# A change to a kernel

A Trainium2 kernel in Tile. Each change is traced through the code before it is run; then its result is given, and at the end why.

## The inputs

From the reference program:

~~~python
D_MODEL = 1024
BATCH = 1
SEQ = 1024
DEPTH = 1
DEC_BATCH = 8
DEC_SEQ = 1
PAST_LEN = 1024
PAGE_SIZE = 128
RW_HEADS = 8
RW_HEAD_DIM = 64
RW_WIDTH = RW_HEADS * RW_HEAD_DIM
DECAY_LORA = 64
AAA_LORA = 64
GATE_LORA = 128
RW_COLS = 3 * RW_WIDTH + DECAY_LORA + AAA_LORA + GATE_LORA
RW_SPLITS = (RW_WIDTH, 2 * RW_WIDTH, 3 * RW_WIDTH, 3 * RW_WIDTH + DECAY_LORA,
             3 * RW_WIDTH + DECAY_LORA + AAA_LORA)
GN_EPS = 64e-5
SWA_HEADS = 8
SWA_KV_HEADS = 2
SWA_GROUPS = SWA_HEADS // SWA_KV_HEADS
SWA_HEAD_DIM = 64
SWA_Q = SWA_HEADS * SWA_HEAD_DIM
SWA_KV = SWA_KV_HEADS * SWA_HEAD_DIM
WINDOW = 128
BLOCK = 128
ROPE_THETA = 500000.0
ROPE_DIM = SWA_HEAD_DIM // 4
MEM_LEN = 256
MEM_HEADS = 4
MEM_HEAD_DIM = 128
MEM_WIDTH = MEM_HEADS * MEM_HEAD_DIM
N_BRANCH = 3
D_FF = 4 * D_MODEL
NORM_EPS = 1e-5
IN_COLS = RW_COLS + SWA_Q + 2 * SWA_KV + MEM_WIDTH + N_BRANCH * D_MODEL
kernel_name = 'hybrid_rwkv7_swa_sink_memxattn_decode_step'
F32 = jnp.float32
~~~

The reference program's inputs, by name, type and shape:

~~~text
x_prompt: float32 [1, 1024, 1024]
x_sample: float32 [8, 1, 1024]
state_rwkv: float32 [1, 8, 8, 64, 64]
state_rwkv_shift: float32 [1, 8, 1792]
cache_swa_k: float32 [1, 8, 128, 2, 64]
cache_swa_v: float32 [1, 8, 128, 2, 64]
cache_mem_k: float32 [1, 8, 256, 4, 128]
cache_mem_v: float32 [1, 8, 256, 4, 128]
mem_prompt: float32 [1, 256, 1024]
norm_mix: float32 [1, 1024]
w_in: float32 [1, 1024, 6144]
rw_mu: float32 [1, 1792]
rw_w0: float32 [1, 512]
rw_w2: float32 [1, 64, 512]
rw_a0: float32 [1, 512]
rw_a2: float32 [1, 64, 512]
rw_g2: float32 [1, 128, 512]
rw_k_k: float32 [1, 512]
rw_k_a: float32 [1, 512]
rw_r_k: float32 [1, 8, 64]
rw_ln_w: float32 [1, 512]
rw_ln_b: float32 [1, 512]
q_norm: float32 [1, 64]
k_norm: float32 [1, 64]
swa_sinks: float32 [1, 8]
mem_norm: float32 [1, 1024]
w_mem_kv: float32 [1, 1024, 1024]
xq_norm: float32 [1, 128]
xk_norm: float32 [1, 128]
w_br_a: float32 [1, 512, 1024]
w_br_b: float32 [1, 512, 1024]
w_br_c: float32 [1, 512, 1024]
w_out: float32 [1, 1024, 1024]
norm_ffn: float32 [1, 1024]
w_up: float32 [1, 1024, 4096]
w_down: float32 [1, 4096, 1024]
~~~

## The kernel

This version passes the check below. Parts that the changes do not touch are left out, as marked.

~~~python
from contextlib import ExitStack
import numpy as np
import concourse.bass as bass
import concourse.tile as tile
from concourse import mybir
from concourse._compat import with_exitstack
F32 = mybir.dt.float32
F32R = mybir.dt.float32r
I32 = mybir.dt.int32
AF = mybir.ActivationFunctionType
ALU = mybir.AluOpType
AX = mybir.AxisListType
PSUM = bass.MemoryType.PSUM
DRAM = bass.MemoryType.DRAM
P = 128
T = 1024
NS = 8
NT = T + NS
D = 1024
KT = D // P
GR = [(0, 384), (384, 384), (768, 264)]
TT = [(i * P, P) for i in range(8)] + [(T, NS)]
RWC = 1792
NRT = RWC // P
Q0, K0, V0, X0, G0 = 1792, 2304, 2432, 2560, 3072
CH = 64
NC_ = T // CH
NEG = -1.0e30
HALF_E = 0.3032653298563167
MAGIC = float(0x5F3759DF)
HQ = NT // 4
CHAIN = {1: 0, 6: 0, 7: 0, 4: 0, 5: 1, 3: 1, 2: 2}
# ... lines 33 to 57 left out
    rs = np.zeros((P, NT), np.float32)
# ... lines 59 to 69 left out
def segments(c0, n):
    out = []
    for g, (s, w) in enumerate(GR):
        a, b = max(c0, s), min(c0 + n, s + w)
        if a < b:
            out.append((g, a - s, a - c0, b - a))
    return out
@with_exitstack
def tile_step(ctx, tc, I, O):
    nc = tc.nc
    V, A, G, PE, SY = nc.vector, nc.scalar, nc.gpsimd, nc.tensor, nc.sync
    cnt = [0]
    def mk(pool, tag, shape, dt=F32, bufs=1):
        cnt[0] += 1
        return pool.tile(list(shape), dt, name=f"{tag}_{cnt[0]}", tag=tag, bufs=bufs)
    cp = ctx.enter_context(tc.tile_pool(name="cp", bufs=1, reuse_waits="tile"))
    ring = ctx.enter_context(tc.tile_pool(name="ring", bufs=1, reuse_waits="tile"))
    hp_, pm_ = ExitStack(), ExitStack()
    hp = hp_.enter_context(tc.tile_pool(name="h", bufs=1, side="right", reuse_waits="tile"))
    pm = pm_.enter_context(tc.tile_pool(name="pm", bufs=1, space=PSUM))
    dr = ctx.enter_context(tc.tile_pool(name="dr", bufs=1, space=DRAM))
    def mm_bank(shape=(P, 512)):
        return mk(pm, "mm", shape, bufs=3)
    def sm_bank(shape=(P, 512)):
        return mk(pm, "sm", shape, bufs=3)
    def cp_bank(shape=(P, 512)):
        return mk(pm, "cp", shape, bufs=2)
    def copy(eng, out, in_):
        if eng is A:
            A.activation(out, in_, AF.Copy)
        else:
            eng.tensor_copy(out, in_)
    def rsqrt(v, y, t):
        V.tensor_scalar(y.bitcast(I32), v.bitcast(I32), 1, None, op0=ALU.logical_shift_right)
        V.tensor_scalar(y.bitcast(I32), y.bitcast(I32), -1.0, MAGIC, op0=ALU.mult, op1=ALU.add)
        for _ in range(3):
            V.tensor_tensor(t, y, y, ALU.mult)
            V.scalar_tensor_tensor(t, t, -0.5, v, ALU.mult, ALU.mult)
            V.scalar_tensor_tensor(y, t, 1.5, y, ALU.add, ALU.mult)
    def const(name, shape):
        t = mk(cp, name, shape)
        SY.dma_start(t, I[name])
        return t
# ... lines 113 to 119 left out
        at = 0
# ... lines 121 to 133 left out
    def wload(src, a, n):
        st = mk(ring, "wst", [P, a, n], F32, 2)
        SY.dma_start(st, src)
        return st
    def wpiece(src, a, n, pool=None, tag="w", hbufs=2, eng=V, st=None):
        st = wload(src, a, n) if st is None else st
        hi = mk(pool or ring, tag + "h", [P, a, n], F32R, hbufs)
        lo = mk(pool or ring, tag + "l", [P, a, n], F32R, hbufs)
        with ExitStack() as held:
            for op in (hold.pop(0) if hold else ()):
                held.enter_context(tc.issue_after(op.ins))
            A.activation(hi, st, AF.Copy)
            last_lo[:] = [eng.tensor_tensor(lo, st, hi.bitcast(F32), ALU.subtract)]
        return hi, lo
    def dense(out, ws, xs, first=True, last=True):
        n = len(ws)
        for k in range(n):
            (wh, wl), (xh, xl) = ws[k], xs[k]
            PE.matmul(out, lhsT=wh, rhs=xh, start=first and k == 0, stop=False)
            PE.matmul(out, lhsT=wh, rhs=xl, start=False, stop=False)
            end = PE.matmul(out, lhsT=wl, rhs=xh, start=False, stop=last and k == n - 1)
        return end
# ... lines 156 to 159 left out
    sp = start.enter_context(tc.tile_pool(name="start", bufs=1, reuse_waits="tile"))
    def norm_tile(pool, xt, rows, gain, on_act, put, bufs=3, fast=False):
        ss = mk(pool, "nss", [P, 3], F32, 3)
        sq, hn = mk(pool, "hsq", [P, D]), mk(pool, "hn", [P, D], F32, bufs)
# ... lines 164 to 176 left out
    def put_x(c0, n):
        def put(b, q):
            for g, off, boff, w in segments(c0, n):
                o = (slice(None), slice(4 * q, 4 * q + 4), slice(off, off + w))
                last[:] = (A.activation(h[g][0][o], b[:, :, boff:boff + w], AF.Copy),
                           V.tensor_tensor(h[g][1][o], b[:, :, boff:boff + w], h[g][0][o].bitcast(F32), ALU.subtract))
        return put
    xts, raw = [], []
# ... lines 185 to 207 left out
    def col(c):
        return pv[:, c:c + 1]
    hsel = const("c_hsel", [P, 2])
    evs = [None, None]
    def in_proj(c0, evac):
        if not hold and evs[0] is not None:
            hold.append((evs[0],))
        w = pre.pop(c0, None) or wpiece(w_in[:, :, c0:c0 + P], KT, P, eng=G)
        for g, (s, n) in enumerate(GR):
            b = mm_bank([P, n])
            dense(b, [(w[0][:, k], w[1][:, k]) for k in range(KT)], [(h[g][0][:, k], h[g][1][:, k]) for k in range(KT)])
            op = evac(g, s, n, b)
        evs[:] = evs[1], op
# ... lines 221 to 230 left out
    todo = list(range(24))
    def gates(n):
        for _ in range(min(n, len(todo))):
            i = todo.pop(0)
            def evac(g, s, w, b):
                gt = mk(hp, "gt", [P, w], F32, 2)
                op = A.activation(gt, b, AF.Tanh, scale=0.5)
                SY.dma_start(gate_d[i, :, s:s + w], gt)
                return op
            in_proj(G0 + i * P, evac)
# ... lines 241 to 248 left out
    ra = rwa.enter_context(tc.tile_pool(name="rwkva", bufs=1, reuse_waits="tile"))
    rk = rw.enter_context(tc.tile_pool(name="rwkvk", bufs=1, side="right", reuse_waits="tile"))
# ... lines 251 to 265 left out
    wh, wl = mk(ra, "lwh", [P, 2, 512], F32R), mk(ra, "lwl", [P, 512], F32R)
# ... lines 267 to 283 left out
    def rw_proj(mt, out):
        z = mk(ra, "z", [P, NT + 1])
        G.memset(z[:, 0:1], 0.0)
        def evac(g, s, n, b):
            return A.activation(z[:, 1 + s:1 + s + n], b, AF.Copy)
        in_proj(mt * P, evac)
        G.tensor_copy(zl[:, :, mt], z[:, T:T + 9])
        V.tensor_tensor(out[:, 0:T], z[:, 0:T], z[:, 1:T + 1], ALU.subtract)
        V.tensor_tensor(out[:, T:NT], shT[:, :, mt], z[:, T + 1:NT + 1], ALU.subtract)
        V.scalar_tensor_tensor(out, out, col(C_MU + mt), z[:, 1:NT + 1], ALU.mult, ALU.add)
# ... lines 294 to 296 left out
    wx = [mk(ra, f"lx{i}", [P, NT], F32R) for i in range(2)]
# ... lines 298 to 303 left out
    A.activation(sg, sg, AF.Tanh, scale=0.5)
    V.tensor_scalar(sg, sg, 0.5, 0.5, op0=ALU.mult, op1=ALU.add)
    def pair_proj(j):
        for mt in (4 + j, j, 8 + j):
            zs = mk(ra, "zso", [P, NT])
            rw_proj(mt, zs)
            SY.dma_start(zs_d[mt], zs)
    pair_proj(0)
    mem_ = ExitStack()
    sp = mem_.enter_context(tc.tile_pool(name="mem", bufs=1, side="right", reuse_waits="tile"))
    def put_mem(t):
        def put(b, q):
            o = (slice(None), slice(4 * q, 4 * q + 4), slice(t * P, t * P + P))
            A.activation(hm[0][o], b, AF.Copy)
            V.tensor_tensor(hm[1][o], b, hm[0][o].bitcast(F32), ALU.subtract)
        return put
# ... lines 320 to 360 left out
    rp = rw.enter_context(tc.tile_pool(name="rwkvb", bufs=1, side="right", reuse_waits="tile"))
    W, Q4, HN = T // 2, T // 4, NC_ // 2
    WS = W + 2 * NS
    def unit(jj, q):
# ... lines 365 to 452 left out
        def ch(t):
            return t[:, 0:W].rearrange("p (c t) -> p c t", t=CH)
# ... lines 455 to 460 left out
        BR, CK = mk(rp, "BR", [P, HN, 2, CH], F32, 2), mk(ra, "CK", [P, HN, 2, CH])
# ... lines 462 to 466 left out
        GM = mk(rp, "GM", [P, HN, 2, P], F32, 2)
# ... lines 468 to 484 left out
        CKT, UV = mk(rp, "CKT", [P, HN, P], F32, 2), mk(rp, "UV", [P, HN, P], F32, 2)
# ... lines 486 to 495 left out
        XW = mk(rp, "XW", [64, 16, 32])
        V.transpose(XW[32:64], gm[0:32, :, 32:64])
        AT = mk(ra, "AT", [P, NT])[:, :1024].rearrange("p (s t) -> p s t", t=32)
        SY.dma_start(AT, a_d[u].rearrange("m k s t -> (m k) s t").unsqueeze(0).to_broadcast([4, 32, 32, 32]))
        X = mk(rp, "X", [P, 8, 32])
# ... lines 501 to 514 left out
        XP = mk(rp, "Y", [32, 16, 32])
# ... lines 516 to 528 left out
        Y = mk(rp, "Y", [P, 4, P])
# ... lines 530 to 532 left out
        for cc in range(4):
            ST = [states[2 * jj + e] for e in range(2)]
# ... lines 535 to 569 left out
        st = mk(rp, "gst", [P, 8, 6])
# ... lines 571 to 596 left out
        st = SY.dma_start(oa_d[pr, :, t0:t0 + Q4].rearrange("j p n -> p j n"), bv[:, 0:W].rearrange("p (j n) -> p j n", j=2))
# ... lines 598 to 600 left out
    def flush(gen):
        for _ in gen:
            pass
    units = [unit(jj, q) for jj in range(2) for q in range(4)]
    FILL = [lambda: pair_proj(2), lambda: pair_proj(3)] + [lambda i=i: gates((2, 2, 2, 2, 2)[i]) for i in range(5)]
# ... lines 606 to 620 left out
    xa = ms_.enter_context(tc.tile_pool(name="xatta", bufs=1, reuse_waits="tile"))
# ... lines 622 to 626 left out
        def evac(g, s, n, b):
            A.activation(xsq[:, s:s + n], b, AF.Square)
            return A.activation(xg[:, s:s + n], b, AF.Copy, scale=col(C_XN))
# ... lines 630 to 656 left out
    xm = smp_.enter_context(tc.tile_pool(name="xsmp", bufs=1, side="right", reuse_waits="tile"))
    xp = ms_.enter_context(tc.tile_pool(name="xattb", bufs=1, side="right", reuse_waits="tile"))
    def xunit(hd, u, xh, xl, sn):
# ... lines 660 to 688 left out
        SY.dma_start(oc_d[hd, :, u * 256:u * 256 + 256], oc)
    def skewed(units, lag=(0, 1, 2)):
        live, now = [], 0
        def advance():
            for q in list(live):
                if now - q[1] in lag and next(q[0], "end") == "end":
                    live.remove(q)
        for g in units:
            live.append((g, now))
            advance()
            now += 1
        while live:
            advance()
            now += 1
# ... lines 703 to 717 left out
    def rwkv_sample():
# ... lines 719 to 726 left out
        def bk(i):
            return vec[:, i].unsqueeze(1).to_broadcast([P, 8, 64])
# ... lines 729 to 749 left out
        Y = mk(xm, "kc", [NS, 512], F32, 5)
        SY.dma_start(Y, ys_d)
        st = mk(xm, "gst", [NS, 8, 6])
        ag = mk(xm, "gag", [NS, 8, 2])
        for i in range(8):
            V.bn_stats(st[:, i], Y[:, i * 64:i * 64 + 64])
            V.bn_aggr(ag[:, i], st[:, i])
        vv = mk(xm, "gvv", [NS, 3, 8])
        V.tensor_scalar(vv[:, 0], ag[:, :, 1], 64e-5, None, op0=ALU.add)
# ... lines 759 to 771 left out
    def xunits():
        for hd in range(4):
            for u in range(4):
                yield xunit(hd, u, *heads[hd])
                side_step(smp, 1)
            gates((1, 1, 1, 1)[hd])
    def xsample():
# ... lines 779 to 789 left out
        sT = mk(xm, "sT", [P, 2, NS, 4])
        late = None
        for i in range(NS):
            qb = mk(xm, "qb", [P, 4, P], F32, 2)
            SY.dma_start(qb, xs_d[i].rearrange("(h d) -> h d", d=P).partition_broadcast(P))
            for mt in range(2):
                yield
                if late:
                    V.tensor_reduce(late[0], late[1], AX.X, ALU.add)
                kc = mk(xm, "kc", [P, 4, P], F32, 5)
                SY.dma_start(kc, I["cache_mem_k"][0, i, mt * P:(mt + 1) * P])
                G.tensor_tensor(kc, kc, qb, ALU.mult)
                late = (sT[:, mt, i], kc)
        yield
        V.tensor_reduce(late[0], late[1], AX.X, ALU.add)
        yield
        b = sm_bank([32, 2, P])
# ... lines 807 to 812 left out
        A.activation(es, b, AF.Exp, bias=sv[:, 4:5], scale=sv[:, 1:2], accum_out=sv[:, 5:6])
# ... lines 814 to 822 left out
        for i in range(NS):
            for mt in range(2):
# ... lines 825 to 831 left out
                if mt == 0:
                    V.tensor_copy(ocs[:, :, i], b)
                else:
                    V.tensor_tensor(ocs[:, :, i], ocs[:, :, i], b, ALU.add)
        SY.dma_start(oc_d[:, :, T:NT].rearrange("h p n -> p h n"), ocs)
    def both():
        r, x = rwkv_sample(), xsample()
        for _ in r:
            next(x, None)
            yield
            next(x, None)
            yield
        for _ in x:
            yield
    smp = both()
    pins = [None, None]
    def side_step(gen, n=1):
        with tc.issue_after(pins[0].ins), tc.issue_after(pins[1].ins):
            for _ in range(n):
                next(gen, None)
    skewed(xunits(), (0, 1, 2))
    ms_.close()
    ob_d = mk(dr, "ob", [4, P, NT])
    sw, swe = ExitStack(), ExitStack()
    ba = swe.enter_context(tc.tile_pool(name="swaa", bufs=1, reuse_waits="tile"))
    bp = sw.enter_context(tc.tile_pool(name="swab", bufs=1, side="right", reuse_waits="tile"))
    kf, ksq = mk(ba, "qf", [P, NT], F32, 2), mk(ba, "qsq", [P, NT])
    rc, rsn = mk(ba, "rc", [P, NT]), mk(ba, "rs", [P, NT])
    SY.dma_start(rc, I["c_rc"])
    SY.dma_start(rsn, I["c_rs"])
# ... lines 862 to 871 left out
    def rope(t):
        for hh in (0, 64):
            SY.dma_start(rot[hh:hh + 8], t[hh + 8:hh + 16])
            SY.dma_start(rot[hh + 8:hh + 16], t[hh:hh + 8])
        V.tensor_tensor(rot, rot, rsn, ALU.mult)
        V.tensor_tensor(t, t, rc, ALU.mult)
        V.tensor_tensor(t, t, rot, ALU.add)
    def head_norm(sq, ntile, post):
        sb = sm_bank([P, 9, 2])
        for i, (c0, n) in enumerate(TT[:ntile]):
            PE.matmul(sb[:n, i], lhsT=sq[:, c0:c0 + n], rhs=hsel, start=True, stop=True)
        sn = mk(bp, "sn", [P, 3, 9, 2], F32, 2)
# ... lines 884 to 891 left out
    def evac_k(g, s, n, b):
        A.activation(ksq[:, s:s + n], b, AF.Square)
        return A.activation(kf[:, s:s + n], b, AF.Copy, scale=col(C_KN))
    in_proj(K0, evac_k)
    sn = head_norm(ksq, 9, 1.0)
    for q in range(3):
        tl = TT[4 * q:4 * q + 4]
        c0, n = tl[0][0], sum(w for _, w in tl)
        b = sm_bank([P, 512])
        for i, (s, w) in enumerate(tl):
            for hh in range(2):
                PE.matmul(b[hh * 64:hh * 64 + 64, s - c0:s - c0 + w],
# ... lines 904 to 906 left out
    KH, KL = mk(bp, "KH", [P, 2, T], F32R), mk(bp, "KL", [P, 2, T], F32R)
# ... lines 908 to 916 left out
    def evac_v(g, s, n, b):
        return A.activation(vf[:, s:s + n], b, AF.Copy)
    in_proj(V0, evac_v)
    G.tensor_copy(vn, vf[:, T:NT])
    VB = mk(bp, "VB", [P, 8, 2, 2, 64], F32R)
# ... lines 922 to 940 left out
    V.tensor_copy(stail, b)
    for i, nm in enumerate(("cache_swa_k", "cache_swa_v")):
        G.dma_start(O[10 + i][0, :, P - 1].rearrange("b a d -> b (a d)"), stail[:, i])
    qs, qss = mk(bp, "qs", [P, NS, 4]), mk(bp, "qss", [P, NS, 4])
    def qtile(j):
        kv = j // 2
        qf, qsq = mk(ba, "qf", [P, NT], F32, 2), mk(ba, "qsq", [P, NT])
        def evac(g, s, n, b):
            A.activation(qsq[:, s:s + n], b, AF.Square)
            return A.activation(qf[:, s:s + n], b, AF.Copy, scale=col(C_QN))
# ... lines 951 to 953 left out
        QH = mk(bp, "QH", [P, 2, T], F32R, 2)
# ... lines 955 to 965 left out
    def qunit(j, n, QH, sn, nsn, ob):
# ... lines 967 to 969 left out
        for a in range(2):
            qc = slice(n * P, n * P + P)
            PE.matmul(b[:, a], lhsT=QH[:, a, qc], rhs=KH[:, kv, k0:k0 + 256], start=True, stop=False)
            PE.matmul(b[:, a], lhsT=QH[:, a, qc], rhs=KL[:, kv, k0:k0 + 256], start=False, stop=False)
            pins[0] = PE.matmul(b[:, a], lhsT=identr, rhs=maskr[:, min(n, 1)], start=False, stop=True)
        mx = mk(bp, "mx", [P, 5, 2], F32, 6)
        pins[1] = V.tensor_reduce(mx[:, 0], b, AX.X, ALU.max)
# ... lines 977 to 988 left out
        yield
        nk = 2 if n else 1
        b = sm_bank([P, 2, 2, P])
        for t in range(nk):
# ... lines 993 to 1008 left out
    def qunits():
        tiles = [qtile(0)]
        for j in range(4):
            if j < 3:
                tiles.append(qtile(j + 1))
            else:
                flush(smp)
                swe.close()
                ep.append(early.enter_context(tc.tile_pool(name="branch", bufs=1, reuse_waits="tile")))
                outs.append(split_out(ep[0], oc_d))
            for n in range(8):
                yield qunit(j, n, *tiles[j])
# ... lines 1021 to 1025 left out
    def ssample():
# ... lines 1027 to 1041 left out
        yield
        prod = mk(xm, "prod", [P, NS, 4])
        V.tensor_tensor(prod, qs, kn.unsqueeze(2).to_broadcast([P, NS, 4]), ALU.mult)
        sT = mk(xm, "sT2", [P, 64])
        for kv in range(2):
# ... lines 1047 to 1053 left out
        for kv in range(2):
            hr = slice(kv * 64, kv * 64 + 64)
            b = sm_bank([64, 2])
            for x, t in enumerate((prod, qss)):
                PE.matmul(b[kv * 32:kv * 32 + 32, x:x + 1], lhsT=t[hr].rearrange("p b g -> p (b g)"), rhs=ones[hr],
                          start=True, stop=True)
# ... lines 1060 to 1066 left out
        PE.transpose(b, sT, ident)
        s = mk(xm, "ss", [64, 130])
        V.tensor_scalar(s[:, 0:128], b, rw_[:, 3:4], None, op0=ALU.mult)
        V.tensor_tensor(s[:, 128:129], rw_[:, 0:1], rw_[:, 3:4], ALU.mult)
# ... lines 1071 to 1074 left out
        A.activation(s, s, AF.Exp, bias=rw_[:, 5:6], accum_out=rw_[:, 6:7])
        vt = []
        for q in range(2):
            vc = mk(xm, "kc", [P, 4, P], F32, 5)
            SY.dma_start(vc, vpast[:, 4 * q:4 * q + 4])
            vt.append(vc)
        yield
        V.reciprocal(rw_[:, 7:8], rw_[:, 6:7])
# ... lines 1083 to 1108 left out
        SY.dma_start(ob_d[:, :, T:NT].rearrange("j p n -> p j n"), obs)
    early = ExitStack()
    outs, ep = [], []
    def split_out(pool, d, x=""):
        oh, ol = [mk(pool, f"o{c}{x}", [P, 4, NT], F32R) for c in "hl"]
        for j in range(4):
            st = mk(ring, "wst", [P, NT], F32, 2)
            SY.dma_start(st, d[j])
            with tc.issue_after(pins[1].ins):
                A.activation(oh[:, j], st, AF.Copy)
                V.tensor_tensor(ol[:, j], st, oh[:, j].bitcast(F32), ALU.subtract)
        return oh, ol
    smp3 = ssample()
    skewed(qunits(), (0, 1, 2))
    flush(smp3)
    sw.close()
    smp_.close()
    br_ = ExitStack()
    mp = br_.enter_context(tc.tile_pool(name="merge", bufs=1, reuse_waits="tile"))
    tot = [mk(mp, f"tot{m}", [P, NT]) for m in range(KT)]
    gates(24)
    hp_.close()
    mg_ = ExitStack()
    mg = mg_.enter_context(tc.tile_pool(name="merged", bufs=1, side="right", reuse_waits="tile"))
    mh, ml = [mk(mg, f"m{c}", [P, KT, NT], F32R) for c in "hl"]
    for i, (d, nm, gi) in enumerate(((oc_d, "w_br_c", 16), (oa_d, "w_br_a", 0), (ob_d, "w_br_b", 8))):
        if i == 0:
            outs.append(split_out(mp, oa_d, 1))
        oh, ol = outs[i]
        wbr = I[nm][0].rearrange("(k p) n -> p k n", p=P)
        for m in range(KT):
            if i == 1 and m == 4:
                outs.append(split_out(ep[0], ob_d))
            if m % 2 == 0:
                w = wpiece(wbr[:, :, m * P:(m + 2) * P], 4, 2 * P)
            c = slice(m % 2 * P, m % 2 * P + P)
            gt = mk(mp, "gl", [P, NT], F32, 2) if i else tot[m]
            SY.dma_start(gt, gate_d[gi + m])
            for g, (s, n) in enumerate(GR):
                b = mm_bank([P, n])
                dense(b, [(w[0][:, k, c], w[1][:, k, c]) for k in range(4)],
# ... lines 1150 to 1153 left out
                if i == 2:
                    A.activation(mh[:, m, s:s + n], tot[m][:, s:s + n], AF.Copy, scale=0.5)
                    V.scalar_tensor_tensor(ml[:, m, s:s + n], tot[m][:, s:s + n], 0.5, mh[:, m, s:s + n].bitcast(F32),
                                           ALU.mult, ALU.subtract)
    br_.close()
    early.close()
    pm_.close()
    def sbuf(name, side=None):
        st = ctx.enter_context(ExitStack())
        return st, st.enter_context(tc.tile_pool(name=name, bufs=1, side=side, reuse_waits="tile"))
    pz = ctx.enter_context(tc.tile_pool(name="pz", bufs=1, space=PSUM))
    cb = [sbuf("cb0")[1], None]
    pp = sbuf("pp")[1]
    def bank(c):
        return mk(pz, f"z{c}", [P, 2, 512], bufs=1 if c else 2)
    def low(lo, x, hi):
        V.tensor_tensor(lo, x, hi.bitcast(F32), ALU.subtract)
    def parts(t):
        return t.rearrange("p (l s n) -> p l s n", l=2, s=2)
    right = {}
    def factor(key, s, i, x):
        hi, lo = mk(cb[s], f"h{i}", [P, HQ], F32R, 4), mk(cb[s], f"l{i}", [P, HQ], F32R, 4)
        A.activation(hi, x, AF.Copy)
        low(lo, x, hi)
        right[key, s, i] = hi, lo
    def sums(b11, b12, b21, b22, t1, t2, eng):
        eng.tensor_tensor(t1, b12, b11, ALU.subtract)
        eng.tensor_tensor(t2, b22, t1, ALU.subtract)
        eng.tensor_tensor(b12, b22, b12, ALU.subtract)
        return {1: b11, 5: t1, 6: t2, 2: b21, 3: b22, 7: b12, 4: b21}
    def put_all(f, put, eng):
        for i in (1, 5, 6, 2, 3, 7, 4):
            if i == 4:
                eng.tensor_tensor(f[4], f[2], f[6], ALU.subtract)
            put(i, f[i])
    x1_d = mk(dr, "x1", [KT, P, NT])
    wout = I["w_out"][0].rearrange("(k p) n -> p k n", p=P)
    wo1_, wo1 = sbuf("wo1")
    wo0_, wo0 = sbuf("wo0")
    tt = mk(wo1, "t", [P, 2, HQ])
    rb = mk(wo1, "rb", [P, 2, HQ])
    xs = [[mk(w, f"x{m}", [P, 2, HQ]) for m in range(KT)] for w in (wo0, wo1)]
    accs = [mk(w, "acc", [P, 2, HQ]) for w in (wo0, wo1)]
    def out_pass(p):
        x, acc = xs[p], accs[p]
        for m in range(KT):
            w = wpiece(wout[:, :, m * P:(m + 1) * P], KT, P)
            SY.dma_start(x[m], parts(xT_d[m])[:, :, p])
            yield last_lo[0]
            z = bank(0)
            for l in range(2):
                c = (2 * l + p) * HQ
                dense(z[:, l, :HQ], [(w[0][:, k], w[1][:, k]) for k in range(KT)],
                      [(mh[:, k, c:c + HQ], ml[:, k, c:c + HQ]) for k in range(KT)])
            V.tensor_tensor(x[m], z[:, :, :HQ], x[m], ALU.add)
            SY.dma_start(parts(x1_d[m])[:, :, p], x[m])
            if m == 0:
                A.activation(acc, x[m], AF.Square)
            else:
                sq = mk(wo0, "sq", [P, 2, HQ], F32, 1)
                A.activation(sq, x[m], AF.Square)
                V.tensor_tensor(acc, acc, sq, ALU.add)
    def second_norm(p):
        x, acc = xs[p], accs[p]
        N3 = HQ // 3
        z = bank(2)
        for i in range(6):
            PE.matmul(z[:N3, 0, i:i + 1], lhsT=acc[:, i // 3, i % 3 * N3:i % 3 * N3 + N3], rhs=ones, start=True, stop=True)
        sn = mk(wo1, "sn", [N3, 3, 6], F32, 2)
        V.tensor_scalar(sn[:, 0], z[:N3, 0, :6], 1.0 / D, 1e-5, op0=ALU.mult, op1=ALU.add)
        rsqrt(sn[:, 0], sn[:, 1], sn[:, 2])
        yield
        z = bank(2)
        for i in range(6):
            PE.matmul(z[:, i // 3, i % 3 * N3:i % 3 * N3 + N3], lhsT=sn[:, 1, i:i + 1].to_broadcast([N3, P]),
                      rhs=ident[:N3, :N3], start=True, stop=True)
        A.activation(rb, z[:, :, :HQ], AF.Copy)
        yield
        def norm(m):
            V.scalar_tensor_tensor(x[m], x[m], col(C_FN + m), rb, ALU.mult, ALU.mult)
        def blocks(k):
            return [x[m][:, l] for m in (k, k + 4) for l in range(2)]
        if p == 0:
            for k in range(4):
                norm(k)
                norm(k + 4)
                f = sums(*blocks(k), tt[:, 0], tt[:, 1], G)
                put_all(f, lambda i, v: factor(k, p, i, v), G)
                yield
        else:
            for k in range(4):
                norm(k)
                factor(k, p, 1, x[k][:, 0])
            f = []
            for k in range(4):
                norm(k + 4)
                t = ubt()
                f.append(sums(*blocks(k), t[:, 0], t[:, 1], G))
            for i in (5, 6, 3, 7, 2, 4):
                for k in range(4):
                    if i == 4:
                        G.tensor_tensor(f[k][4], f[k][2], f[k][6], ALU.subtract)
                    factor(k, p, i, f[k][i])
    for _ in out_pass(0):
        pass
    norm = second_norm(0)
    for m, op in enumerate(out_pass(1)):
        if m > 1:
            with tc.issue_after(op.ins):
                next(norm, None)
    for _ in norm:
        pass
    wo0_.close()
    mg_.close()
    u_d = mk(dr, "u", [32, P, NT])
    wup = I["w_up"][0].rearrange("(k p) n -> p k n", p=P)
    wdn = I["w_down"][0].rearrange("(k p) n -> p k n", p=P)
    cb[1] = sbuf("cb1", "right")[1]
    ub = [sbuf("ub", "right")[1]]
    pb_, pb = sbuf("pb", "right")
    up_, up = sbuf("up", "right")
    cnt_u, feeds = [0], {}
    def ubt(shape=(P, 2, HQ)):
        cnt_u[0] += 1
        return mk(ub[cnt_u[0] % len(ub)], "ub", shape, F32, 4)
    def stream(units, load, block, keys, done, slots, lead=None, after=None):
        seq = []
        for u in range(units + 1):
            for i in (1, 5, 4, 6, 2, 3, 7) if u or not lead else (1, 5, 6, 3, 7, 2):
                if i == 4 and u > 0:
                    seq.append((u - 1, 4))
                elif i != 4 and u < units:
                    seq.append((u, i))
        free = list(slots)
        raw, ws, left, zt = {0: load(0)}, {}, {}, {}
        if not lead:
            raw[1] = load(1)
        at = [0]
        def add(u, i, x, y, op):
            s = ws[u, i] = mk(pp, "sw", [P, len(keys(u)), P], F32, 3)
            k = 0
            for q in raw[u]:
                v, w = [block(q, *z) if type(z) is tuple else None for z in (x, y)]
                n = (v if v is not None else w).shape[1]
                v, w = [z[:, k:k + n] if b is None else b for z, b in ((x, v), (y, w))]
                G.tensor_tensor(s[:, k:k + n], v, w, op)
                k += n
        def segs(t, u, x):
            if type(x) is not tuple:
                return [(t, x)]
            out, k = [], 0
            for b in raw[u]:
                v = block(b, *x)
                out.append((t[:, k:k + v.shape[1]], v))
                k += v.shape[1]
            return out
        def fill():
            while at[0] < len(seq) and seq[at[0]][0] in raw and free:
                u, i = seq[at[0]]
                at[0] += 1
                if i == 5:
                    add(u, 5, (1, 0), (1, 1), ALU.add)
                    add(u, 6, ws[u, 5], (0, 0), ALU.subtract)
                    add(u, 3, (0, 1), ws[u, 6], ALU.subtract)
                elif i == 7:
                    add(u, 7, (0, 0), (1, 0), ALU.subtract)
                x = {1: (0, 0), 2: (0, 1), 4: (1, 1)}.get(i)
                x = ws[u, i] if x is None else x
                sl = free.pop(0)
                t = mk(sl[0], sl[1], [P, 2, len(keys(u)), P], F32R, sl[2])
                for (hi, v), (lo, _) in zip(segs(t[:, 0], u, x), segs(t[:, 1], u, x)):
                    A.activation(hi, v, AF.Copy)
                    low(lo, v, hi)
                left[u, i] = t, sl
                if i == 4 and u + 2 < units:
                    raw[u + 2] = load(u + 2)
        def prod(u, i, ss):
            c = CHAIN[i]
            if (u, c) not in zt:
                zt[u, c] = bank(c)
            z, t = zt[u, c], left[u, i][0]
            go = i in (1, 5, 2)
            ks = keys(u)
            nk = len(ks)
            for k in range(nk):
                for q, (a, b) in enumerate(((0, 0), (0, 1), (1, 0))):
                    for s in ss:
                        op = PE.matmul(z[:, s, :HQ], lhsT=t[:, a, k], rhs=right[ks[k], s, i][b], start=go and k + q == 0,
                                  stop=q == 2 and k == nk - 1, skip_group_check=not go)
            done(u, i, z[:, ss[0]:ss[-1] + 1, :HQ], slice(ss[0], ss[-1] + 1))
            return op
        def release(u, i):
            free.append(left[u, i][1])
            fill()
        fill()
        n = 0
        if lead:
            for n, (u, i) in enumerate(seq[:6]):
                with tc.issue_after(prod(u, i, (0,)).ins):
                    lead(n)
            raw[1] = load(1)
            for u, i in seq[:6]:
                prod(u, i, (1,))
                release(u, i)
            n = 6
        while n < len(seq):
            u, i = seq[n]
            prod(u, i, (0, 1))
            release(u, i)
            if after:
                after(u, i)
            n += 1
    cv, us = {}, {}
    wsx, tf = [], []
    def load_up(u):
        t = [mk(*((wsx[1], "wsx") if u % 2 else (ring, "wst")), [P, KT, P], F32, 2) for _ in range(2)]
        for i in range(2):
            SY.dma_start(t[i], wup[:, :, (2 * u + i) * P:(2 * u + i + 1) * P])
        return [t]
    def done_up(u, i, z, ss):
        if i in (1, 5, 6):
            if (u, i) not in cv:
                cv[u, i] = mk(up, "cv", [P, 2, HQ], F32, 5)
            A.activation(cv[u, i][:, ss], z, AF.Copy)
            return
        a, l = {2: (0, 0), 3: (0, 1), 7: (1, 1), 4: (1, 0)}[i]
        if (u, i) not in us:
            us[u, i] = mk(up, "us", [P, 2, HQ], F32, 3)
        o = us[u, i][:, ss]
        if i == 4:
            A.activation(o, z, AF.Relu)
            V.tensor_tensor(o, o, o, ALU.mult)
        else:
            c = cv[u, {2: 1, 3: 6, 7: 5}[i]][:, ss]
            V.tensor_tensor(c, z, c, ALU.add)
            V.scalar_tensor_tensor(o, c, 0.0, c, ALU.max, ALU.mult)
        if ss.stop == 2:
            SY.dma_start(parts(u_d[2 * u + a])[:, l], us[u, i])
    def feed(r, early=False):
        b = []
        for j in range(2):
            for l in range(2):
                b.append(ubt())
                SY.dma_start(b[-1], parts(u_d[2 * r + j])[:, l])
        t1, t2 = [mk(tf[1], "tf", [P, 2, HQ], F32, 4) if early else ubt() for _ in range(2)]
        feeds[r] = sums(*b, t1, t2, G)
    def feed_put(r):
        def put(i, x):
            for s in range(2):
                factor(("u", r), s, i, x[:, s])
        return put
    def after_up(u, i):
        if u == 13 and i == 4:
            feed(0, True)
            feed(1, True)
        if u == 15:
            for r in range(2):
                f = feeds[r]
                feed_put(r)(i, f[i])
                if i == 2:
                    G.tensor_tensor(f[4], f[2], f[6], ALU.subtract)
    norm = second_norm(1)
    def lead(n):
        if n in (1, 4):
            next(norm)
        if n == 5:
            for _ in norm:
                pass
            wo1_.close()
            ub.append(sbuf("ub2")[1])
            wsx[:] = sbuf("wsx")
            tf[:] = sbuf("tf", "right")
    rs = [(ring, "wh", 2), (ring, "wl", 2)]
    stream(16, load_up, lambda t, a, j: t[a][:, 4 * j:4 * j + 4], lambda u: range(4), done_up,
           rs + [(pb, "pa", 1)] + rs + [(pb, "pb", 1)], lead, after_up)
    wsx[0].close()
    x1 = []
    dp = [sbuf("down0")[1]]
    def load_x1(n):
        if len(x1) == 2:
            for st in (tf[0], up_, pb_):
                st.close()
            dp.append(sbuf("down1", "right")[1])
            ub.append(sbuf("ub3", "right")[1])
        for m in range(len(x1), len(x1) + n):
            x1.append(mk(dp[-1], f"x{m}", [P, NT]))
            SY.dma_start(x1[m], x1_d[m])
    SZ = (2, 3, 3, 3, 3, 2)
    pairs = [range(sum(SZ[:c]), sum(SZ[:c + 1])) for c in range(len(SZ))]
    def load_dn(u):
        r, c = pairs[u // 4], u % 4 * 256
        t = [mk(ring, "wst", [P, 4, 256], F32, 2)]
        SY.dma_start(t[0], wdn[:, 2 * r[0]:2 * r[0] + 4, c:c + 256])
        if len(r) == 3:
            t.append(mk(dp[1], "wx", [P, 2, 256], F32, 2))
            SY.dma_start(t[1], wdn[:, 2 * r[2]:2 * r[2] + 2, c:c + 256])
        return t
    def done_dn(u, i, z, ss):
        a, l = {1: (0, 0), 2: (0, 0), 5: (1, 1), 7: (1, 1), 6: (0, 1), 3: (0, 1), 4: (1, 0)}[i]
        c = parts(x1[2 * (u % 4) + a])[:, l]
        V.tensor_tensor(c, z, c, ALU.add)
    fq = []
    def feeding(r):
        feed(r)
        f = feeds[r]
        for i in (1, 5, 6, 2, 3, 7, 4):
            if i == 4:
                G.tensor_tensor(f[4], f[2], f[6], ALU.subtract)
            feed_put(r)(i, f[i])
            yield True
    def after(u, i):
        if u < 2 and i == 3:
            load_x1(2)
        c, j = u // 4, u % 4
        if c + 1 < len(SZ):
            ahead = [r for r in pairs[c + 1] if r - 4 < pairs[c][0]]
            late = [r for r in pairs[c + 1] if r not in ahead]
            if j < len(ahead) and i == 1:
                fq.append(feeding(ahead[j]))
            while fq and next(fq[0], None) is None:
                fq.pop(0)
            if j == 2 and i == 1:
                for r in late:
                    feed(r)
            if j == 3:
                for r in late:
                    f = feeds[r]
                    feed_put(r)(i, f[i])
                    if i == 2:
                        G.tensor_tensor(f[4], f[2], f[6], ALU.subtract)
        if c == len(SZ) - 1 and i in (3, 4):
            m = 2 * j + (i == 4)
            z = bank(2)
            zz = z.rearrange("p l (t n) -> p (l t) n", n=P)
            for t in range(8):
                PE.transpose(zz[:, t], x1[m][:, t * P:(t + 1) * P], ident)
            yt = mk(ring, "wst", [P, 8, P], F32, 2)
            A.activation(yt, zz, AF.Copy)
            SY.dma_start(O[0][0, :, m * P:(m + 1) * P].rearrange("(t p) d -> p t d", p=P), yt)
            if m % 4 == 3:
                z = bank(2)
                for q in range(4):
                    PE.transpose(z[:NS, 0, q * P:(q + 1) * P], x1[m - 3 + q][:, T:NT], ident)
                yt = ubt((NS, 512))
                A.activation(yt, z[:NS, 0], AF.Copy)
                SY.dma_start(O[1].rearrange("b s d -> (b s) d")[:, (m - 3) * P:(m + 1) * P], yt)
    load_x1(2)
    load_x1(2)
    for r in pairs[0][2:]:
        for _ in feeding(r):
            pass
    stream(4 * len(SZ), load_dn, lambda t, a, j: t.rearrange("p (r j) (i n) -> p r j i n", j=2, i=2)[:, :, j, a],
           lambda u: [("u", r) for r in pairs[u // 4]], done_dn, rs + rs, after=after)
_INS = ["x_prompt", "x_sample", "state_rwkv", "state_rwkv_shift", "cache_swa_k", "cache_swa_v", "cache_mem_k",
        "cache_mem_v", "mem_prompt", "norm_mix", "w_in", "rw_mu", "rw_w0", "rw_w2", "rw_a0", "rw_a2", "rw_g2",
        "rw_k_k", "rw_k_a", "rw_r_k", "rw_ln_w", "rw_ln_b", "q_norm", "k_norm", "swa_sinks", "mem_norm", "w_mem_kv",
        "xq_norm", "xk_norm", "w_br_a", "w_br_b", "w_br_c", "w_out", "norm_ffn", "w_up", "w_down"]
_OUTS = [(1, 1024, 1024), (8, 1, 1024), (1, 1, 8, 64, 64), (1, 1, 1792), (1, 1, 128, 2, 64), (1, 1, 128, 2, 64),
         (1, 1, 256, 4, 128), (1, 1, 256, 4, 128), (1, 8, 8, 64, 64), (1, 8, 1792), (1, 8, 128, 2, 64),
         (1, 8, 128, 2, 64)]
def kernel(**inputs):
    import concourse.bacc as bacc
    from concourse.bass_utils import run_bass_kernel_spmd
    nc = bacc.Bacc("TRN2", target_bir_lowering=False, num_devices=1)
    arrays, ins, outs = {}, {}, []
    for name, a in list({n: inputs[n] for n in _INS}.items()) + list(consts().items()):
        a = np.ascontiguousarray(a)
        arrays[f"in_{name}"] = a
        ins[name] = nc.dram_tensor(f"in_{name}", a.shape, mybir.dt.from_np(a.dtype), kind="ExternalInput").ap()
    for i, shape in enumerate(_OUTS):
        outs.append(nc.dram_tensor(f"out_{i}", shape, F32, kind="ExternalOutput").ap())
    with tile.TileContext(nc) as tc:
        tile_step(tc, ins, outs)
    r = run_bass_kernel_spmd(nc, [arrays], core_ids=[0])
    return tuple(r.results[0][f"out_{i}"] for i in range(len(_OUTS)))
~~~

## The check

Each version is built for the chip and then run in the instruction-level simulator with its race detector on. The run must end, and the outputs must be finite and agree with the reference within bounds. A version can fail by a data race, a semaphore race, a deadlock, NaN or inf, wrong values, a read of memory that it has not written, or a refusal by the build. The simulator fills memory that was never written with NaN and refuses most reads of bytes that still belong to an earlier tile. Tile gives a tile its slot at its first write; tiles of one tag take their slots in the order in which the code first writes them, while other ready work may be reordered; a deadlock over slots is found when the kernel is built.

## Change 1, to the kernel above

~~~diff
--- before.py
+++ after.py
@@ -1171,11 +1171,22 @@
     def parts(t):
         return t.rearrange("p (l s n) -> p l s n", l=2, s=2)
     right = {}
-    def factor(key, s, i, x):
-        hi, lo = mk(cb[s], f"h{i}", [P, HQ], F32R, 4), mk(cb[s], f"l{i}", [P, HQ], F32R, 4)
+    twos = {}
+    def factor_tiles(c, i):
+        return [mk(cb[c], f"{x}{i}", [P, 2, HQ], F32R, 2) for x in "hl"]
+    def factor(k, s, i, x):
+        if (k // 2, s, i) not in twos:
+            twos[k // 2, s, i] = factor_tiles(s, i)
+        hi, lo = [t[:, k % 2] for t in twos[k // 2, s, i]]
         A.activation(hi, x, AF.Copy)
         low(lo, x, hi)
-        right[key, s, i] = hi, lo
+        right[k, s, i] = hi, lo
+    def factor_u(r, i, x):
+        hi, lo = factor_tiles(r % 2, i)
+        A.activation(hi, x, AF.Copy)
+        low(lo, x, hi)
+        for s in range(2):
+            right[("u", r), s, i] = hi[:, s], lo[:, s]
     def sums(b11, b12, b21, b22, t1, t2, eng):
         eng.tensor_tensor(t1, b12, b11, ALU.subtract)
         eng.tensor_tensor(t2, b22, t1, ALU.subtract)
@@ -1265,7 +1276,7 @@
         pass
     wo0_.close()
     mg_.close()
-    u_d = mk(dr, "u", [32, P, NT])
+    u_d = mk(dr, "u", [16, 7, P, 2, HQ])
     wup = I["w_up"][0].rearrange("(k p) n -> p k n", p=P)
     wdn = I["w_down"][0].rearrange("(k p) n -> p k n", p=P)
     cb[1] = sbuf("cb1", "right")[1]
@@ -1273,27 +1284,49 @@
     pb_, pb = sbuf("pb", "right")
     up_, up = sbuf("up", "right")
     cnt_u, feeds = [0], {}
+    NU = 16
+    SZ = (2, 3, 3, 3, 3, 2)
+    pairs = [range(sum(SZ[:c]), sum(SZ[:c + 1])) for c in range(len(SZ))]
+    ORDER = (1, 5, 6, 2, 3, 7, 4)
     def ubt(shape=(P, 2, HQ)):
         cnt_u[0] += 1
         return mk(ub[cnt_u[0] % len(ub)], "ub", shape, F32, 4)
-    def stream(units, load, block, keys, done, slots, lead=None, after=None):
+    def load(u):
+        if u < NU:
+            t = [mk(*((wsx[1], "wsx") if u % 2 else (ring, "wst")), [P, KT, P], F32, 2) for _ in range(2)]
+            for i in range(2):
+                SY.dma_start(t[i], wup[:, :, (2 * u + i) * P:(2 * u + i + 1) * P])
+            return [t]
+        u -= NU
+        r, c = pairs[u // 4], u % 4 * 256
+        t = [mk(ring, "wst", [P, 4, 256], F32, 2)]
+        SY.dma_start(t[0], wdn[:, 2 * r[0]:2 * r[0] + 4, c:c + 256])
+        if len(r) == 3:
+            t.append(mk(dp[1], "wx", [P, 2, 256], F32, 2))
+            SY.dma_start(t[1], wdn[:, 2 * r[2]:2 * r[2] + 2, c:c + 256])
+        return t
+    def block(u, t, a, j):
+        if u < NU:
+            return t[a][:, 4 * j:4 * j + 4]
+        return t.rearrange("p (r j) (i n) -> p r j i n", j=2, i=2)[:, :, j, a]
+    def keys(u):
+        return range(4) if u < NU else [("u", r) for r in pairs[(u - NU) // 4]]
+    def stream(units, done, slots, lead, after):
         seq = []
         for u in range(units + 1):
-            for i in (1, 5, 4, 6, 2, 3, 7) if u or not lead else (1, 5, 6, 3, 7, 2):
+            for i in (1, 5, 4, 6, 2, 3, 7) if u else (1, 5, 6, 3, 7, 2):
                 if i == 4 and u > 0:
                     seq.append((u - 1, 4))
                 elif i != 4 and u < units:
                     seq.append((u, i))
         free = list(slots)
         raw, ws, left, zt = {0: load(0)}, {}, {}, {}
-        if not lead:
-            raw[1] = load(1)
         at = [0]
         def add(u, i, x, y, op):
             s = ws[u, i] = mk(pp, "sw", [P, len(keys(u)), P], F32, 3)
             k = 0
             for q in raw[u]:
-                v, w = [block(q, *z) if type(z) is tuple else None for z in (x, y)]
+                v, w = [block(u, q, *z) if type(z) is tuple else None for z in (x, y)]
                 n = (v if v is not None else w).shape[1]
                 v, w = [z[:, k:k + n] if b is None else b for z, b in ((x, v), (y, w))]
                 G.tensor_tensor(s[:, k:k + n], v, w, op)
@@ -1303,13 +1336,16 @@
                 return [(t, x)]
             out, k = [], 0
             for b in raw[u]:
-                v = block(b, *x)
+                v = block(u, b, *x)
                 out.append((t[:, k:k + v.shape[1]], v))
                 k += v.shape[1]
             return out
         def fill():
-            while at[0] < len(seq) and seq[at[0]][0] in raw and free:
+            while at[0] < len(seq) and seq[at[0]][0] in raw:
                 u, i = seq[at[0]]
+                ok = [sl for sl in free if u < NU or sl[0] is ring]
+                if not ok:
+                    return
                 at[0] += 1
                 if i == 5:
                     add(u, 5, (1, 0), (1, 1), ALU.add)
@@ -1319,14 +1355,17 @@
                     add(u, 7, (0, 0), (1, 0), ALU.subtract)
                 x = {1: (0, 0), 2: (0, 1), 4: (1, 1)}.get(i)
                 x = ws[u, i] if x is None else x
-                sl = free.pop(0)
+                sl = ok[0]
+                free.remove(sl)
                 t = mk(sl[0], sl[1], [P, 2, len(keys(u)), P], F32R, sl[2])
                 for (hi, v), (lo, _) in zip(segs(t[:, 0], u, x), segs(t[:, 1], u, x)):
                     A.activation(hi, v, AF.Copy)
                     low(lo, v, hi)
                 left[u, i] = t, sl
-                if i == 4 and u + 2 < units:
-                    raw[u + 2] = load(u + 2)
+                if i == 4:
+                    split.add(u)
+                    if u + 2 < units:
+                        raw[u + 2] = load(u + 2)
         def prod(u, i, ss):
             c = CHAIN[i]
             if (u, c) not in zt:
@@ -1346,39 +1385,27 @@
             free.append(left[u, i][1])
             fill()
         fill()
-        n = 0
-        if lead:
-            for n, (u, i) in enumerate(seq[:6]):
-                with tc.issue_after(prod(u, i, (0,)).ins):
-                    lead(n)
-            raw[1] = load(1)
-            for u, i in seq[:6]:
-                prod(u, i, (1,))
-                release(u, i)
-            n = 6
-        while n < len(seq):
-            u, i = seq[n]
+        for n, (u, i) in enumerate(seq[:6]):
+            with tc.issue_after(prod(u, i, (0,)).ins):
+                lead(n)
+        raw[1] = load(1)
+        for u, i in seq[:6]:
+            prod(u, i, (1,))
+            release(u, i)
+        for u, i in seq[6:]:
             prod(u, i, (0, 1))
             release(u, i)
-            if after:
-                after(u, i)
-            n += 1
-    cv, us = {}, {}
-    wsx, tf = [], []
-    def load_up(u):
-        t = [mk(*((wsx[1], "wsx") if u % 2 else (ring, "wst")), [P, KT, P], F32, 2) for _ in range(2)]
-        for i in range(2):
-            SY.dma_start(t[i], wup[:, :, (2 * u + i) * P:(2 * u + i + 1) * P])
-        return [t]
+            after(u, i)
+    cv, us, tq, split, whole = {}, {}, {}, set(), set()
+    wsx, tf, dp, x1 = [], [], [], []
     def done_up(u, i, z, ss):
         if i in (1, 5, 6):
             if (u, i) not in cv:
-                cv[u, i] = mk(up, "cv", [P, 2, HQ], F32, 5)
+                cv[u, i] = mk(up, "cv", [P, 2, HQ], F32, 4)
             A.activation(cv[u, i][:, ss], z, AF.Copy)
             return
-        a, l = {2: (0, 0), 3: (0, 1), 7: (1, 1), 4: (1, 0)}[i]
         if (u, i) not in us:
-            us[u, i] = mk(up, "us", [P, 2, HQ], F32, 3)
+            us[u, i] = mk(up, "us", [P, 2, HQ], F32, 6)
         o = us[u, i][:, ss]
         if i == 4:
             A.activation(o, z, AF.Relu)
@@ -1387,31 +1414,52 @@
             c = cv[u, {2: 1, 3: 6, 7: 5}[i]][:, ss]
             V.tensor_tensor(c, z, c, ALU.add)
             V.scalar_tensor_tensor(o, c, 0.0, c, ALU.max, ALU.mult)
-        if ss.stop == 2:
-            SY.dma_start(parts(u_d[2 * u + a])[:, l], us[u, i])
-    def feed(r, early=False):
-        b = []
-        for j in range(2):
-            for l in range(2):
-                b.append(ubt())
-                SY.dma_start(b[-1], parts(u_d[2 * r + j])[:, l])
-        t1, t2 = [mk(tf[1], "tf", [P, 2, HQ], F32, 4) if early else ubt() for _ in range(2)]
-        feeds[r] = sums(*b, t1, t2, G)
-    def feed_put(r):
-        def put(i, x):
-            for s in range(2):
-                factor(("u", r), s, i, x[:, s])
-        return put
-    def after_up(u, i):
-        if u == 13 and i == 4:
-            feed(0, True)
-            feed(1, True)
-        if u == 15:
-            for r in range(2):
-                f = feeds[r]
-                feed_put(r)(i, f[i])
-                if i == 2:
-                    G.tensor_tensor(f[4], f[2], f[6], ALU.subtract)
+        if ss.stop < 2:
+            return
+        o = us[u, i]
+        whole.add((u, i))
+        def put(k, t):
+            SY.dma_start(u_d[u, k - 1], t)
+        def diff(k, x, y, t=None):
+            t = mk(up, "us", [P, 2, HQ], F32, 6) if t is None else t
+            G.tensor_tensor(t, x, y, ALU.subtract)
+            tq[u, k] = t
+            put(k, t)
+        if i == 2:
+            put(1, o)
+        if i in (2, 3) and {(u, 2), (u, 3)} <= whole:
+            diff(5, us[u, 3], us[u, 2])
+        if {(u, 7), (u, 3), (u, 2)} <= whole and (u, 6) not in tq:
+            put(3, us[u, 7])
+            diff(6, us[u, 7], tq[u, 5])
+            diff(7, us[u, 7], us[u, 3], us[u, 3])
+        if i == 4:
+            put(2, o)
+            diff(4, o, tq[u, 6])
+    def feed(r, i):
+        feeds[r, i] = ubt()
+        SY.dma_start(feeds[r, i], u_d[r, i - 1])
+    def feed_put(r, i):
+        factor_u(r, i, feeds.pop((r, i)))
+    def load_x1(n):
+        if not x1:
+            wsx[0].close()
+            dp.append(sbuf("down0")[1])
+        if len(x1) == 2:
+            for st in (tf[0], up_, pb_):
+                st.close()
+            ub.remove(tf[1])
+            dp.append(sbuf("down1", "right")[1])
+            ub.append(sbuf("ub3", "right")[1])
+        for m in range(len(x1), len(x1) + n):
+            x1.append(mk(dp[-1], f"x{m}", [P, NT]))
+            SY.dma_start(x1[m], x1_d[m])
+    def done_dn(u, i, z, ss):
+        a, l = {1: (0, 0), 2: (0, 0), 5: (1, 1), 7: (1, 1), 6: (0, 1), 3: (0, 1), 4: (1, 0)}[i]
+        c = parts(x1[2 * (u % 4) + a])[:, l]
+        V.tensor_tensor(c, z, c, ALU.add)
+    def done(u, i, z, ss):
+        done_up(u, i, z, ss) if u < NU else done_dn(u - NU, i, z, ss)
     norm = second_norm(1)
     def lead(n):
         if n in (1, 4):
@@ -1423,64 +1471,54 @@
             ub.append(sbuf("ub2")[1])
             wsx[:] = sbuf("wsx")
             tf[:] = sbuf("tf", "right")
-    rs = [(ring, "wh", 2), (ring, "wl", 2)]
-    stream(16, load_up, lambda t, a, j: t[a][:, 4 * j:4 * j + 4], lambda u: range(4), done_up,
-           rs + [(pb, "pa", 1)] + rs + [(pb, "pb", 1)], lead, after_up)
-    wsx[0].close()
-    x1 = []
-    dp = [sbuf("down0")[1]]
-    def load_x1(n):
-        if len(x1) == 2:
-            for st in (tf[0], up_, pb_):
-                st.close()
-            dp.append(sbuf("down1", "right")[1])
-            ub.append(sbuf("ub3", "right")[1])
-        for m in range(len(x1), len(x1) + n):
-            x1.append(mk(dp[-1], f"x{m}", [P, NT]))
-            SY.dma_start(x1[m], x1_d[m])
-    SZ = (2, 3, 3, 3, 3, 2)
-    pairs = [range(sum(SZ[:c]), sum(SZ[:c + 1])) for c in range(len(SZ))]
-    def load_dn(u):
-        r, c = pairs[u // 4], u % 4 * 256
-        t = [mk(ring, "wst", [P, 4, 256], F32, 2)]
-        SY.dma_start(t[0], wdn[:, 2 * r[0]:2 * r[0] + 4, c:c + 256])
-        if len(r) == 3:
-            t.append(mk(dp[1], "wx", [P, 2, 256], F32, 2))
-            SY.dma_start(t[1], wdn[:, 2 * r[2]:2 * r[2] + 2, c:c + 256])
-        return t
-    def done_dn(u, i, z, ss):
-        a, l = {1: (0, 0), 2: (0, 0), 5: (1, 1), 7: (1, 1), 6: (0, 1), 3: (0, 1), 4: (1, 0)}[i]
-        c = parts(x1[2 * (u % 4) + a])[:, l]
-        V.tensor_tensor(c, z, c, ALU.add)
-    fq = []
+            ub.append(tf[1])
+    fq, due = [], []
     def feeding(r):
-        feed(r)
-        f = feeds[r]
-        for i in (1, 5, 6, 2, 3, 7, 4):
+        for i in ORDER:
+            feed(r, i)
+        for i in ORDER:
+            feed_put(r, i)
+            yield True
+    def late(rs):
+        todo = [(r, i) for i in ORDER for r in rs]
+        for f in todo[:PLACES]:
+            feed(*f)
+        due[:] = todo[PLACES:]
+    def late_put(rs, i):
+        for r in rs:
+            feed_put(r, i)
+        for _ in rs:
+            if due:
+                feed(*due.pop(0))
+    PLACES = 11
+    def after_up(u, i):
+        if u == 13 and i == 4:
+            late(range(2))
+        if u == 15:
+            if i == 7:
+                assert 15 in split
+                load_x1(2)
+            late_put(range(2), i)
             if i == 4:
-                G.tensor_tensor(f[4], f[2], f[6], ALU.subtract)
-            feed_put(r)(i, f[i])
-            yield True
+                load_x1(2)
     def after(u, i):
+        if u < NU:
+            return after_up(u, i)
+        u -= NU
         if u < 2 and i == 3:
             load_x1(2)
         c, j = u // 4, u % 4
         if c + 1 < len(SZ):
             ahead = [r for r in pairs[c + 1] if r - 4 < pairs[c][0]]
-            late = [r for r in pairs[c + 1] if r not in ahead]
+            rest = [r for r in pairs[c + 1] if r not in ahead]
             if j < len(ahead) and i == 1:
                 fq.append(feeding(ahead[j]))
             while fq and next(fq[0], None) is None:
                 fq.pop(0)
             if j == 2 and i == 1:
-                for r in late:
-                    feed(r)
+                late(rest)
             if j == 3:
-                for r in late:
-                    f = feeds[r]
-                    feed_put(r)(i, f[i])
-                    if i == 2:
-                        G.tensor_tensor(f[4], f[2], f[6], ALU.subtract)
+                late_put(rest, i)
         if c == len(SZ) - 1 and i in (3, 4):
             m = 2 * j + (i == 4)
             z = bank(2)
@@ -1497,13 +1535,8 @@
                 yt = ubt((NS, 512))
                 A.activation(yt, z[:NS, 0], AF.Copy)
                 SY.dma_start(O[1].rearrange("b s d -> (b s) d")[:, (m - 3) * P:(m + 1) * P], yt)
-    load_x1(2)
-    load_x1(2)
-    for r in pairs[0][2:]:
-        for _ in feeding(r):
-            pass
-    stream(4 * len(SZ), load_dn, lambda t, a, j: t.rearrange("p (r j) (i n) -> p r j i n", j=2, i=2)[:, :, j, a],
-           lambda u: [("u", r) for r in pairs[u // 4]], done_dn, rs + rs, after=after)
+    rs = [(ring, "wh", 2), (ring, "wl", 2)]
+    stream(NU + 4 * len(SZ), done, rs + [(pb, "pa", 1)] + rs + [(pb, "pb", 1)], lead, after)
 _INS = ["x_prompt", "x_sample", "state_rwkv", "state_rwkv_shift", "cache_swa_k", "cache_swa_v", "cache_mem_k",
         "cache_mem_v", "mem_prompt", "norm_mix", "w_in", "rw_mu", "rw_w0", "rw_w2", "rw_a0", "rw_a2", "rw_g2",
         "rw_k_k", "rw_k_a", "rw_r_k", "rw_ln_w", "rw_ln_b", "q_norm", "k_norm", "swa_sinks", "mem_norm", "w_mem_kv",
~~~

### Trace

1. Diff hunks, in order.
- `factor`, `factor_u`: factor tiles become `[P, 2, HQ]`, 2 buffers, tags `h{i}`/`l{i}` in `cb[0]`, `cb[1]`.
- `u_d` becomes `[16, 7, P, 2, HQ]`.
- `load`, `block`, `keys` merge the up and down streams.
- `fill` restricts down units to `ring` slots and records `split`.
- `stream` always runs `lead`.
- `done_up`: `cv` 5 to 4, `us` 3 to 6; differences are made on GpSimd and stored.
- `feed`, `feed_put`, `load_x1`, `lead`, `late`, `late_put`, `after_up`, `after`: tf joins `ub`, pools close inside the stream, feeds become rationed.

2. Factor shapes. In the up part, `twos[k // 2, s, i]` makes two tiles per tag and pool for k = 0..3, so two buffers suffice. `t[:, k % 2]` is `[P, 258]`, matching `x`. `factor_u` takes `x` of `[P, 2, 258]`, and `right` gets `hi[:, s]`, again `[P, 258]`, as `rhs` for `z[:, s, :HQ]`. Shapes close.

3. Factor slots. r uses `cb[r % 2]` with two buffers, so r reuses r - 4. For c = 0, `r - 4 < pairs[c][0]` gives ahead [2, 3] and leaves 4. r = 0 and 1 displace up tiles whose last reader is `prod(15, i)`, and `late_put(range(2), i)` follows exactly that product. r = 4 displaces r = 0 in `after(19, i)`, after `prod(19, i)`. r = 5 goes over r = 1; its i = 4 comes at `after(20, 7)`, and (19, 4) has been issued by then. No wait points forward.

4. Algebra of `u_d`. The old blocks were b11 = us2, b12 = us3, b22 = us7, b21 = us4. The old sums were 5 = b12 - b11, 6 = b22 - (5), 7 = b22 - b12, 2 = b21, 3 = b22, 4 = b21 - (6). The new lines write `put(1, o)` at i = 2, `diff(5, us3, us2)`, `put(3, us7)`, `diff(6, us7, tq5)`, `diff(7, us7, us3, us3)`, `put(2, o)` at i = 4 and `diff(4, o, tq6)`. All seven agree. GpSimd sees only SBUF operands here.

5. Unit 0 runs s = 0 for (1, 5, 6, 3, 7, 2), then s = 1. With stop = 1, `done_up` returns early. In the second pass `whole` gains 3, 7, 2; at 2 both conditions hold and indices 1, 5, 3, 6, 7 go out once. In later units the order is 2, 3, 7: at 3 only the first condition holds, at 7 only the second. `(u, 6) not in tq` stops a repeat.

6. Slots of `us`: first writes per unit are us2, us3, d5, us7, d6, us4, d4. At d4 six are taken, but us2 is free after `put(1)` and d5. Every slot a tile needs has its readers earlier in the code. For `cv`, three per unit: cv(u+1, 5) needs cv(u, 1), read at (u, 2). Four suffice.

7. Weight slots at the join. Unit u starts at index 6 + 7(u - 1): (15, 1) is 104, (15, 7) 110, (16, 1) 111, (16, 5) 112, (15, 4) 113. Slots repeat with period 6: wh, wl, pa, wh, wl, pb. Index 111 gets slot 3 (wh), 112 slot 4 (wl), 113 slot 5 (pb), 114 wh, 115 wl. Index 116 meets pa, is refused, and is filled when (16, 1) returns wh. Does `assert 15 in split` hold? (15, 4) is filled when (15, 6), index 107, is released, before `after(15, 7)`. It holds, and all reads of unit 15's `wsx` tiles precede the close.

8. Down loads. `load(16)` is called at the fill of (14, 4), `load(17)` at that of (15, 4); each takes one `wst` tile. `dp[1]` is first needed for u = 20, after `after(15, 4)` opened it. `x1[0:2]` load at (15, 7), before (16, 1); 2 and 3 at (15, 4), before (17, 1).

9. Space, in bytes. Known tags: ring 24640, pp 6144, cb 116480 (118272 before), ub 8320, pb 8192, up 20800 (16640 before), ub2 8320, down0 8256 for wsx, tf 8320. The new sum is 209472. When down1 and ub3 (37184) replace tf, up and pb (37312), it is 209344. The old code at that second point had 207104 - 33152 + 37184 = 211136 beside the same `cp`. The new peak lies below one that fits.

10. Feed places. `second_norm(1)` takes ubt counts 1 to 4. `late(range(2))` takes 5 to 15: tf gets 5, 8, 11, 14, ub gets 6, 9, 12, 15, ub2 gets 7, 10, 13. After (15, 1), 16 goes to ub2's free place, and 17 to tf, where count 5 was just read. Count 18 goes to ub after count 6 was read. No feed waits on a later reader.

11. tf closing. `after(16, 1)` precedes `after(15, 4)` and starts `feeding(2)`: counts 19 to 25. Counts 20 and 23 lie in tf, holding (2, 5) and (2, 3). (2, 5) is read at `after(16, 5)`, but (2, 3) only at `after(16, 3)`, after `load_x1(2)` has closed `tf[0]`. Does something overwrite it? In opening order, down1's x2..x7 and wx cover 28864 bytes of the freed span, while tf lay at 28992 and beyond, beneath ub3. The first ub3 tile comes from `feeding(3)`, which starts at `after(17, 5)`, once `feeding(2)` is exhausted. So the overwriting write follows the read in the code, and a tile's release depends on all its accessors. On the printed lines the contents survive. Whether the builder objects to a read after the close is not shown, so this stays the weakest point.

12. Later chunks. `late([4])` feeds 7 at (18, 1), after (3, 4) was put. For c = 1, rest [6, 7] takes 11 of 12 places at (22, 1), after `feeding(5)` is finished. The PSUM chains keep two bank-0 buffers, enough for units 15 and 16 overlapping at (15, 4). DRAM rows r are written by unit r long before their feeds, and Tile tracks that dependence.

13. Weighing. Values, slots, space and the join close. The riskiest new access is the read of feed (2, 3) from tf after its pool is closed; it closes on the release that depends on all accessors and on `feeding(3)` starting only after `feeding(2)`. The forecast is a pass, with real doubt left at that read.

Verdict before the run: it passes the check (chance of passing: 57 in 100).

### Result

The version passed the check. It also gave the right result on a Trainium2 chip.

## Why change 1 passed

A near version read memory that it had not written, or went out of bounds:

~~~text
RuntimeError: Attempt to read data for sbuf tensor us_2121_14154 (id: 1438) accessed memory that's potentially conflicting with
  - qb_1298_8194 (line 84, id: 906)
~~~

From that version to this one:

~~~diff
--- before.py
+++ after.py
@@ -1397,5 +1397,5 @@
             release(u, i)
             after(u, i)
-    cv, us, tq, split = {}, {}, {}, set()
+    cv, us, tq, split, whole = {}, {}, {}, set(), set()
     wsx, tf, dp, x1 = [], [], [], []
     def done_up(u, i, z, ss):
@@ -1418,4 +1418,5 @@
             return
         o = us[u, i]
+        whole.add((u, i))
         def put(k, t):
             SY.dma_start(u_d[u, k - 1], t)
@@ -1427,7 +1428,7 @@
         if i == 2:
             put(1, o)
-        if i in (2, 3) and {(u, 2), (u, 3)} <= us.keys():
+        if i in (2, 3) and {(u, 2), (u, 3)} <= whole:
             diff(5, us[u, 3], us[u, 2])
-        if i in (7, 3, 2) and {(u, 7), (u, 3)} <= us.keys() and (u, 5) in tq and (u, 6) not in tq:
+        if {(u, 7), (u, 3), (u, 2)} <= whole and (u, 6) not in tq:
             put(3, us[u, 7])
             diff(6, us[u, 7], tq[u, 5])
~~~

The easiest place to break is unit 0, the only unit computed in halves. `prod(u, i, (0,))` runs over (1, 5, 6, 3, 7, 2), then `prod(u, i, (1,))` over the same order. For i = 3, 7 and 2 the first pass creates `us[u, i]` but fills only `us[u, i][:, 0]`, so a key in `us` does not mean a full tile. At second-pass i = 3, `us[0, 2]` and `us[0, 7]` still lack half 1. `if ss.stop < 2: return`, `whole.add((u, i))` and the tests on `whole` delay differences 5, 6 and 7 to i = 2, when all three tiles are complete; difference 4 comes later, at i = 4.

The near version tested `us.keys()`. At i = 3 both tests already held, so `diff(5, us[u, 3], us[u, 2])` and `put(3, us[u, 7])` read unwritten halves. Its message names a `us` tile whose bytes conflict with `qb`, an earlier tile of a closed pool.

The rule comes from the message and the check: the simulator refuses most reads of bytes that still belong to an earlier tile. Order among instructions does not help, since the missing half's write comes later in the code. Later units run both halves at once, so there the two tests coincide.

The trace in hindsight. The forecast was right. Step 5 decided it: the early return at stop = 1 and `whole` reaching 3, 7, 2 only in the second pass.
Step 6 is false for unit 0: "first writes per unit are us2, us3, d5, us7"; there the order is us3, us7, us2, d5, d6, us4, d4, and the oldest of the six tiles at d4 is us3, free after `put(7, t)`, not us2.
The result settles step 11's doubt: feed (2, 3), count 23, is read after its pool closes, and the build and the run accept it. That the pools of step 9 fit is settled too, though the result does not print the sum.

To carry over. When a tile is filled in halves over two passes and a test decides when to combine several such tiles, check that it records complete writes and not the tile's existence, tracing the split unit in its own order.
